# A change to a kernel

A Trainium2 kernel in raw Bass for eight cores. Each change is traced through the code before it is run; then its result is given, and at the end why.

## The inputs

From the reference program:

~~~python
D_MODEL = 1024
BATCH = 8
SEQ = 4096
DEPTH = 1
DEC_BATCH = 128
DEC_SEQ = 1
PAST_LEN = 16384
N_META = 16
MIX_WIDTH = D_MODEL
ATTN_WIDTH = MIX_WIDTH // 2
POOL_WIDTH = MIX_WIDTH - ATTN_WIDTH
HEAD_DIM = 64
N_HEADS = ATTN_WIDTH // HEAD_DIM
N_KV_HEADS = max(1, N_HEADS // 4)
GQA_GROUP = N_HEADS // N_KV_HEADS
WINDOW = 128
BLOCK = 128
SM_SCALE = HEAD_DIM ** -0.5
POOL_WINDOWS = (2, 4, 8, 16)
N_POOL_GROUPS = len(POOL_WINDOWS)
POOL_GROUP_WIDTH = POOL_WIDTH // N_POOL_GROUPS
POOL_STATE = max(POOL_WINDOWS) - 1
D_FF = ((8 * D_MODEL // 3 + 127) // 128) * 128
CONV_WIDTH = 3
CONV_STATE = CONV_WIDTH - 1
QKV_WIDTH = (N_HEADS + 2 * N_KV_HEADS) * HEAD_DIM
IN_WIDTH = QKV_WIDTH + POOL_WIDTH
RMS_EPS = 1e-6
F32 = jnp.float32
def setup_inputs(seed: int = 0) -> dict:
    key = jax.random.key(seed)
    ks = jax.random.split(key, 24)
    def nrm(k, shape, scale):
        return jax.random.normal(k, shape, F32) * scale
    def gain(k, shape):
        return 1.0 + nrm(k, shape, 0.05)
    return {
        'x_prompt': nrm(ks[0], (BATCH, SEQ, D_MODEL), 1.0),
        'x_sample': nrm(ks[1], (DEC_BATCH, DEC_SEQ, D_MODEL), 1.0),
        'cache_k': nrm(ks[2], (DEPTH, DEC_BATCH, WINDOW, N_KV_HEADS, HEAD_DIM), 1.0),
        'cache_v': nrm(ks[3], (DEPTH, DEC_BATCH, WINDOW, N_KV_HEADS, HEAD_DIM), 1.0),
        'state_pool': nrm(ks[4], (DEPTH, DEC_BATCH, POOL_STATE, POOL_WIDTH), 1.0),
        'state_conv': nrm(ks[5], (DEPTH, DEC_BATCH, CONV_STATE, 2 * D_FF), 1.0),
        'meta': nrm(ks[6], (N_META, D_MODEL), 1.0),
        'w_in': nrm(ks[7], (DEPTH, D_MODEL, IN_WIDTH), D_MODEL ** -0.5),
        'b_in': nrm(ks[8], (DEPTH, IN_WIDTH), 0.02),
        'sinks': nrm(ks[9], (DEPTH, N_HEADS), 1.0),
        'w_pool': nrm(ks[10], (DEPTH, N_POOL_GROUPS, POOL_GROUP_WIDTH, POOL_GROUP_WIDTH), POOL_GROUP_WIDTH ** -0.5),
        'pool_scale': 1.0 + nrm(ks[11], (DEPTH, POOL_WIDTH), 0.1),
        'g_attn_out': gain(ks[12], (DEPTH, ATTN_WIDTH)),
        'g_pool_out': gain(ks[13], (DEPTH, POOL_WIDTH)),
        'w_o': nrm(ks[14], (DEPTH, MIX_WIDTH, D_MODEL), MIX_WIDTH ** -0.5),
        'g_pre_mix': gain(ks[15], (DEPTH, D_MODEL)),
        'g_post_mix': gain(ks[16], (DEPTH, D_MODEL)),
        'g_pre_ffn': gain(ks[17], (DEPTH, D_MODEL)),
        'g_post_ffn': gain(ks[18], (DEPTH, D_MODEL)),
        'w_up': nrm(ks[19], (DEPTH, D_MODEL, 2 * D_FF), D_MODEL ** -0.5),
        'conv_w': nrm(ks[20], (DEPTH, CONV_WIDTH, 2 * D_FF), CONV_WIDTH ** -0.5),
        'conv_b': nrm(ks[21], (DEPTH, 2 * D_FF), 0.02),
        'w_down': nrm(ks[22], (DEPTH, D_FF, D_MODEL), D_FF ** -0.5),
    }
~~~

## The kernel

This version passes the check below. Parts that the changes do not touch are left out, as marked.

~~~python
import contextlib
import numpy as np
import concourse.bass as bass
import concourse.mybir as mybir
from concourse.bass_utils import run_bass_kernel_spmd
F32 = mybir.dt.float32
BF16 = mybir.dt.bfloat16
AF = mybir.ActivationFunctionType
ALU = mybir.AluOpType
AX = mybir.AxisListType
D = 1024
NIN = 1280
DFF = 2816
# ... lines 14 to 18 left out
HAL = 16
# ... lines 20 to 25 left out
class Banks:
    def __init__(self):
        self.freed_by = {}
    def claim(self, bank, sem, value):
        before = self.freed_by.get(bank)
        self.freed_by[bank] = (sem, value)
        return before
def build_program():
# ... lines 34 to 78 left out
    with contextlib.ExitStack() as top:
        t = Names()
        s = Names()
        def sb(stack, name, shape, dtype):
            return stack.enter_context(nc.sbuf_tensor(name, list(shape), dtype))
        def ring(stack, name, shape, dtype, n):
            return [sb(stack, "%s%d" % (name, i), shape, dtype) for i in range(n)]
        def sem(name):
            return top.enter_context(nc.semaphore(name))
        t.ps = top.enter_context(nc.psum_tensor("ps", [128, 8, 512], F32))
        t.ident_f = sb(top, "ident_f", [128, 128], F32)
# ... lines 90 to 92 left out
        t.stat = ring(top, "stat", [128, 8], F32, 8)
        W_up01 = sb(top, "W_up01", [128, 24576], BF16)
        W_in = sb(top, "W_in", [128, 8 * NIN], BF16)
# ... lines 96 to 98 left out
        t.W_in = W_in[:].rearrange("p (c n) -> p c n", c=8)
# ... lines 100 to 113 left out
        s.g_ev = sem("g_ev")
        s.g_mm = sem("g_mm")
        s.v_sb = sem("v_sb")
        s.v_mm = sem("v_mm")
# ... lines 118 to 120 left out
        s.qk = sem("qk")
        s.pt_sb = sem("pt_sb")
        s.pt_tr = sem("pt_tr")
        s.attn = sem("attn")
        s.pv = sem("pv")
# ... lines 126 to 133 stand in the diff
        s.z = sem("z")
        s.wo_mm = sem("wo_mm")
        s.d_kc = sem("d_kc")
# ... lines 137 to 159 left out
        s.u0 = sem("u0")
        s.z_mm = sem("z_mm")
        s.z0 = sem("z0")
        s.d_x = [sem("d_x0"), sem("d_x1")]
        s.a_sq = sem("a_sq")
        s.u_halo = sem("u_halo")
        s.scores = sem("scores")
        s.p_zero = sem("p_zero")
        s.sd = sem("sd")
# ... lines 169 to 174 stand in the diff
        s.g_sq = sem("g_sq")
        s.s_max = sem("s_max")
        s.s_exp = sem("s_exp")
# ... lines 178 to 181 left out
        s.a_ms = sem("a_ms")
        s.a_rstd = sem("a_rstd")
        s.rd = sem("rd")
# ... lines 185 to 191 stand in the diff
        s.d_win = [sem("d_win0"), sem("d_win1"), sem("d_win2"), sem("d_win3")]
        s.d_wo = [sem("d_wo0"), sem("d_wo1"), sem("d_wo2"), sem("d_wo3")]
        s.x_zero = sem("x_zero")
# ... lines 195 to 228 left out
        with contextlib.ExitStack() as s1:
            t.W_o = sb(s1, "W_o", [128, 8, D], BF16)
# ... lines 231 to 240 left out
            t.B = sb(s1, "B", [128, 8, 256], BF16)
# ... lines 242 to 259 left out
            t.rd = ring(s1, "rd", [128, 8], F32, 2)
            t.P = ring(s1, "P", [128, 4, 256], BF16, 2)
            t.PT = ring(s1, "PT", [128, 8, 128], BF16, 2)
            t.attn = ring(s1, "attn_sb", [128, 512], F32, 2)
            t.mix_in = ring(s1, "mix_in", [128, D], BF16, 2)
            t.mixT = sb(s1, "mixT", [128, 8, 128], BF16)
            t.z = ring(s1, "z", [128, D], F32, 2)
            t.q0T = sb(s1, "q_b0", [128, 4, 128], BF16)
            t.k0m = sb(s1, "k0m", [128, 16], BF16)
# ... lines 269 to 274 stand in the diff
            t.ws0 = sb(s1, "ws0", [128, 4, NS], F32)
            t.A0 = sb(s1, "A0", [128, 4, 32], F32)
            t.B0 = sb(s1, "B0", [128, 3, 32], F32)
# ... lines 278 to 356 left out
def bank(t, i):
    return t.ps[:, i, :]
def bank_bf(t, i):
    return t.ps[:, i, :].bitcast(BF16).rearrange("p (c t) -> p c t", c=8)
def mean_sq(e, t, s, st, out, in_, n, done):
    e.tensor_scalar(out=out, in0=in_, scalar1=1.0 / n, scalar2=EPS, op0=ALU.mult, op1=ALU.add).then_inc(done, 1)
# ... lines 363 to 378 stand in the diff
        return None, None
    return super_of(B) + 1, (B - 1) % 4
def norm_of_slot(p):
    B = ORD[p]
    return B + 8 if 0 < B <= 24 else None
def norm_after_slot(p):
    for n in range(p + 1, NSLOT):
        if norm_of_slot(n) is not None:
            return norm_of_slot(n) if norm_of_slot(p) is not None or p < 0 else None
    return None
# ... lines 389 to 397 stand in the diff
        if before:
            pe.wait_ge(before[0], before[1])
    def a_tr(a):
        pe.wait_ge(s.a_xb, a + 1)
        wait_bank(claim(TRB, s.a_xT, a + 1))
# ... lines 403 to 432 stand in the diff
        k0 = 240 if B == 0 else 0
        for g in range(2):
            wait_bank(claim(QKB[g], s.probs, 8 * p + 4 * half + 2 * g + 2))
# ... lines 436 to 448 left out
        ins.then_inc(s.qk, 1)
    def pt(p, half):
        pe.wait_ge(s.probs, 8 * p + 4 * half + 4)
        wait_bank(claim(PTB, s.pt_sb, 2 * p + half + 1))
        for n in range(8):
            ins = pe.transpose(out=bank_bf(t, PTB)[:, n, :], in_=t.P[half][:, n // 2, (n % 2) * 128:(n % 2 + 1) * 128],
                               identity=t.ident_b[:])
        ins.then_inc(s.pt_tr, 1)
    def pv(p):
        B = ORD[p]
        if B > 0:
            pe.wait_ge(s.v_sb, B)
        pe.wait_ge(s.pt_sb, 2 * p + 2)
        wait_bank(claim(PVB, s.attn, p + 1))
# ... lines 463 to 472 stand in the diff
        if B == 0:
            pe.wait_ge(s.dd0, 5)
            dd = t.dd0
        else:
            pe.wait_ge(s.dd, 4 * super_of(B))
# ... lines 478 to 504 stand in the diff
            wait_bank(claim(TRB, s.kt_sb, p + 1))
            for i in range(4):
                ins = pe.transpose(out=bank(t, TRB)[:, i * 128:(i + 1) * 128], in_=t.Kc[:, 4 * p + i, :], identity=t.ident_f[:])
            ins.then_inc(s.kt_tr, 1)
        elif p == 4:
# ... lines 510 to 512 left out
            wait_bank(claim(TRB, s.s_sb, 2))
# ... lines 514 to 517 left out
        elif p == 5:
            pe.wait_ge(s.s_sb, 2)
            wait_bank(claim(TRB, s.s_all, 1))
            pe.transpose(out=bank(t, TRB)[:, 0:128], in_=t.St[:], identity=t.ident_f[:]).then_inc(s.s_mm, 1)
# ... lines 522 to 559 left out
        ins = pe.transpose(out=bank(t, PTB)[:, i * 44:(i + 1) * 44], in_=t.cw_in[0:44, i, :], identity=t.ident_f[0:44, 0:44])
# ... lines 561 to 574 left out
    for i, c0 in enumerate((512, 0, 128, 256)):
# ... lines 576 to 580 left out
    for c in range(8):
        ins = pe.matmul(out=bank(t, 6)[:, 0:128], lhsT=t.W_in[:, c, 384:512], rhs=x0[:, c, :], start=(c == 0), stop=(c == 7))
    ins.then_inc(s.z_mm, 1)
    pe.wait_ge(s.cw_sb, 1)
    claim(PTB, s.z0, 1)
    for c in range(8):
        ins = pe.matmul(out=bank(t, PTB)[:, 0:256], lhsT=x0[:, c, :], rhs=t.W_in[:, c, 512:768], start=(c == 0), stop=(c == 7))
    ins.then_inc(s.z_mm, 1)
    claim(7, s.z0, 2)
# ... lines 590 to 596 stand in the diff
    for B in range(1, 5):
# ... lines 598 to 637 stand in the diff
        if a >= 2:
            act.wait_ge(s.a_tr, a - 1)
        act.activation(out=t.xb[a % 2][:], in_=t.x[a % 2][:], func=AF.Square, accum_out=t.ssq[a % 2][:, 0:1]).then_inc(s.a_sq, 1)
    def evacuate(sn, name):
        n = chunk_no(sn, name)
        ps = bank(t, st.ring[(sn, name)])
        act.wait_ge(s.g_mm, n + 1)
        if name == "k":
            out, bias, scale = t.kT[sn % 2][:, 128:640], t.fm[:, 4:5], 1.0
        elif name[0] == "q":
            i = int(name[1])
            out, bias, scale = t.qT[sn % 2][:, i, :], t.fmq[:, i:i + 1], 0.125
        else:
            g = int(name[1])
            act.wait_ge(s.u_halo, sn)
            out, bias, scale = t.uT[:, g, HAL:HAL + 512], t.fm[:, 6 + g:7 + g], 1.0
        act.activation(out=out, in_=ps, func=AF.Identity, bias=bias, scale=scale).then_inc(s.g_ev, 1)
    def exps(p, half, js):
        B = ORD[p]
        k0 = 240 if B == 0 else 112 if B == 1 else 0
        for j in js:
            act.wait_ge(s.scores, 4 * p + 2 * half + j + 1)
            for i in range(2):
                h = heads(half, j)[i]
# ... lines 662 to 669 stand in the diff
                               bias=t.nm[p % 2][:, h:h + 1], scale=1.0, accum_out=t.den[p % 2][:, h:h + 1]).then_inc(s.probs, 1)
    def sink_exp(p):
        act.wait_ge(s.sd, p + 1)
        act.activation(out=t.es[p % 2][:], in_=t.sd[p % 2][:], func=AF.Exp).then_inc(s.es, 1)
    def pt_evac(p):
        act.wait_ge(s.pt_tr, 2 * p + 2)
        if p > 0:
            act.wait_ge(s.pv, p)
        act.copy(out=t.PT[1][:], in_=bank_bf(t, PTB)).then_inc(s.pt_sb, 1)
    def f_sq_attn(p):
        act.wait_ge(s.attn, p + 1)
        if ORD[p] == 0:
            act.wait_ge(s.attn_s, 1)
        if p >= 2:
            act.wait_ge(s.g_tr, p - 1)
        act.activation(out=t.mix_in[p % 2][:, 0:512], in_=t.attn[p % 2][:], func=AF.Square,
                       accum_out=t.ssq[2 + p % 2][:, 0:1]).then_inc(s.f_sq, 1)
    def f_sq_pool(p):
# ... lines 688 to 703 stand in the diff
            act.copy(out=t.KT[:, p * 512:(p + 1) * 512], in_=bank(t, TRB)).then_inc(s.kt_sb, 1)
        elif p == 6:
            act.wait_ge(s.s_max, 1)
            act.activation(out=t.Pm[:], in_=t.Sall[:], func=AF.Exp, bias=t.sm[:, 2:3], scale=1.0, accum_out=t.sm[:, 3:4]).then_inc(s.s_exp, 1)
            act.activation(out=t.sm[:, 4:5], in_=t.sink_hb[:], func=AF.Exp, bias=t.sm[:, 2:3], scale=1.0).then_inc(s.s_exp, 1)
        elif p == 7:
            act.wait_ge(s.s_mm, 4)
            act.copy(out=t.PTs[:], in_=bank(t, TRB)[:, 0:128]).then_inc(s.s_pt, 1)
        elif p == 8:
            act.wait_ge(s.s_mm, 5)
            act.copy(out=t.OT[:], in_=bank(t, TRB)[:, 0:128]).then_inc(s.s_ot, 1)
# ... lines 715 to 729 left out
    for g in range(4):
        ps = bank(t, 3)[:, g * 128:(g + 1) * 128]
        act.activation(out=t.U0[:, g, 16:32], in_=ps[:, 112:128], func=AF.Identity, bias=t.fm[:, 6 + g:7 + g], scale=1.0).then_inc(s.u0, 1)
        act.activation(out=t.us0[:, g, :], in_=ps[:, 0:16], func=AF.Identity, bias=t.fm[:, 6 + g:7 + g], scale=1.0).then_inc(s.u0, 1)
    act.wait_ge(s.z_mm, 2)
    act.wait_ge(s.q0_zero, 1)
    ps = bank(t, 4)[:, 0:128]
    act.activation(out=t.kT[1][:, 0:128], in_=ps, func=AF.Identity, bias=t.fm[:, 4:5], scale=1.0).then_inc(s.k_halo, 1)
    act.activation(out=t.k0m[:], in_=ps[:, 112:128], func=AF.Identity, bias=t.fm[:, 4:5], scale=1.0)
    act.activation(out=t.k0f[:], in_=ps[:, 0:16], func=AF.Identity, bias=t.fm[:, 4:5], scale=1.0).then_inc(s.k0f, 1)
    for i in range(4):
        ps = bank(t, 6)[:, 0:128] if i == 3 else bank(t, 4)[:, 128 * (i + 1):128 * (i + 2)]
        if i == 3:
            act.wait_ge(s.z_mm, 3)
        act.activation(out=t.q0T[:, i, :], in_=ps, func=AF.Identity, bias=t.fmq[:, i:i + 1], scale=0.125)
        for g in range(2):
# ... lines 746 to 752 stand in the diff
    exps(0, 0, (0, 1))
    exps(0, 1, (0, 1))
# ... lines 755 to 786 stand in the diff
        ins.then_inc(s.dve, 1)
        dve.wait_ge(s.dve, st.dve)
    def a_mean(a):
        dve.wait_ge(s.a_sq, a + 1)
        mean_sq(dve, t, s, st, t.stat[a % 2][:, 0:1], t.ssq[a % 2][:, 0:1], D, s.a_ms)
    def a_scale(a):
        dve.wait_ge(s.a_rstd, a + 1)
        dve.tensor_scalar(out=t.xb[a % 2][:], in0=t.x[a % 2][:], scalar1=t.stat[a % 2][:, 1:2], scalar2=None,
                          op0=ALU.mult).then_inc(s.a_xb, 1)
    def a_evac(a):
# ... lines 797 to 799 left out
        else:
            sn, bi = super_of(a), (a - 1) % 4
            if sn > 2:
                dve.wait_ge(s.v_mm, 4 * (sn - 2))
            out = t.xT[sn % 2][:, :, bi * 128:(bi + 1) * 128]
# ... lines 805 to 811 stand in the diff
            step(dve.tensor_tensor(out=t.kv_out[:, 128:256], in0=ps[:, 128:256], in1=t.b_v[:], op=ALU.add))
            step(dve.tensor_tensor(out=t.kv_out[:, 0:128], in0=ps[:, 0:128], in1=t.b_k[:], op=ALU.add))
            dve.tensor_copy(out=t.v[B % 12][:], in_=t.kv_out[:, 128:256]).then_inc(s.v_sb, 1)
        else:
            dve.tensor_tensor(out=t.v[B % 12][:], in0=ps[:, 0:128], in1=t.b_v[:], op=ALU.add).then_inc(s.v_sb, 1)
    def score(p, half, j):
        B = ORD[p]
        k0 = 240 if B == 0 else 112 if B == 1 else 0
        h = heads(half, j)[0]
        dve.wait_ge(s.qk, 2 * p + half + 1)
# ... lines 822 to 824 left out
        step(dve.tensor_reduce(out=t.mx[p % 2][:, h:h + 2], in_=bank(t, QKB[j]).rearrange("p (i k) -> p i k", i=2)[:, :, k0:256],
                               axis=AX.X, op=ALU.max))
        dve.scalar_tensor_tensor(out=t.nm[p % 2][:, h:h + 2], in0=t.mx[p % 2][:, h:h + 2], scalar=-1.0, in1=t.nsink[:, h:h + 2],
                                 op0=ALU.mult, op1=ALU.min).then_inc(s.scores, 1)
# ... lines 829 to 833 left out
    def recip(p):
        dve.wait_ge(s.probs, 8 * p + 8)
        dve.wait_ge(s.es, p + 1)
        step(dve.tensor_tensor(out=t.den[p % 2][:], in0=t.den[p % 2][:], in1=t.es[p % 2][:], op=ALU.add))
        dve.reciprocal(out=t.rd[p % 2][:], in_=t.den[p % 2][:]).then_inc(s.rd, 1)
    def pt_evac(p):
        dve.wait_ge(s.pt_tr, 2 * p + 1)
        if p > 0:
            dve.wait_ge(s.pv, p)
        dve.tensor_copy(out=t.PT[0][:], in_=bank_bf(t, PTB)).then_inc(s.pt_sb, 1)
    def attn(p):
# ... lines 845 to 851 stand in the diff
        if ORD[p] == 0:
            dve.wait_ge(s.d_attns, 128)
            dve.wait_ge(s.attn, p + 1)
            dve.tensor_copy(out=t.attn[p % 2][0:NS, :], in_=t.attn0[0:NS, :]).then_inc(s.attn_s, 1)
    def diff(sn, idx):
        w = 4 * (sn - 1) + idx
        g = GROUP_ORDER[idx]
        dve.wait_ge(s.win_sum, w + 1)
        if idx == 0 and sn > 2:
            dve.wait_ge(s.pool_mm, POS[4 * (sn - 2)] + 1)
        dve.scalar_tensor_tensor(out=t.dd[sn % 2][:, g, :], in0=t.win[w % 3][:, HAL:HAL + 512], scalar=1.0 / POOL_W[g],
                                 in1=t.uT[:, g, HAL:HAL + 512], op0=ALU.mult, op1=ALU.subtract).then_inc(s.dd, 1)
# ... lines 864 to 876 stand in the diff
            dve.wait_ge(s.wo_mm, 2 * p)
        dve.tensor_copy(out=t.mixT[:], in_=bank_bf(t, TRB)).then_inc(s.mixT, 1)
    def g_mean(p):
        q = t.ssq[4 + p % 2]
        dve.wait_ge(s.g_sq, 2 * p + 2)
        step(dve.tensor_tensor(out=q[:, 2:3], in0=q[:, 0:1], in1=q[:, 1:2], op=ALU.add))
        mean_sq(dve, t, s, st, t.stat[4 + p % 2][:, 0:1], q[:, 2:3], D, s.g_ms)
    def z_out(p):
        dve.wait_ge(s.g_rstd, p + 1)
        for half in range(2):
            dve.scalar_tensor_tensor(out=t.z[p % 2][:, half * 512:(half + 1) * 512], in0=bank(t, st.ring[("wo", p, half)]),
                                     scalar=t.stat[4 + p % 2][:, 1:2], in1=t.g_post_mix_bc[:, half * 512:(half + 1) * 512],
                                     op0=ALU.mult, op1=ALU.mult).then_inc(s.z, 1)
    def sample(p):
        if p == 3:
            dve.wait_ge(s.q0z, 8)
            dve.wait_ge(s.k0f, 1)
            dve.tensor_tensor(out=t.qk0[:].rearrange("p (h b) -> p h b", b=NS), in0=t.q0z[:],
                              in1=t.k0f[:].unsqueeze(1).to_broadcast([128, 8, NS]), op=ALU.mult).then_inc(s.qk0, 1)
# ... lines 896 to 974 left out
    dve.tensor_scalar(out=t.nsink[:], in0=t.sink_bc[:], scalar1=-1.0, scalar2=None, op0=ALU.mult).then_inc(s.fm, 1)
    dve.wait_ge(s.row_tr, 2)
    dve.tensor_copy(out=t.cwb[:].rearrange("p c i -> p i c"), in_=bank(t, PTB)[:, 0:176].rearrange("p (i c) -> p i c", i=4)).then_inc(s.cw_sb, 1)
    dve.tensor_tensor(out=t.W_pool[:].rearrange("p g e -> p (g e)"), in0=t.wp_in[:], in1=t.ps_bc[:], op=ALU.mult).then_inc(s.wpool, 1)
    step(dve.tensor_copy(out=t.b_k[:], in_=t.b_kvu[:, 0:128]))
    dve.wait_ge(s.wpool, 1)
# ... lines 981 to 987 stand in the diff
    norm(6)
    norm(7)
    norm(8)
    for B in range(1, 5):
        v_evac(B)
    dve.wait_ge(s.fm, 3)
    for half in range(2):
# ... lines 995 to 1000 left out
    for g in range(4):
        dve.wait_ge(s.sum0, (1, 2, 3, 4)[g])
        src = (t.A0, t.B0, t.C0, t.E0)[g]
        step(dve.tensor_tensor(out=t.d0[:], in0=src[:, 16:32] if g == 3 else src[:, 0, 16:32], in1=t.cinv[:, g, :], op=ALU.mult))
        dve.tensor_tensor(out=t.dd0[:, g, 112:128], in0=t.d0[:], in1=t.U0[:, g, 16:32], op=ALU.subtract).then_inc(s.dd0, 1)
        dve.wait_ge(s.dd0, g + 1)
    a_mean(9)
# ... lines 1008 to 1060 stand in the diff
    return 16 * sum(2 if ORD[x] == 0 else 1 for x in range(p % 2, p + 1, 2))
def mix_pool(pool, d, t, s, st):
    def step(ins):
        st.pl += 1
        ins.then_inc(s.pl, 1)
        pool.wait_ge(s.pl, st.pl)
# ... lines 1067 to 1069 left out
    def a_pow(a):
        pool.wait_ge(s.a_ms, a + 1)
        power(t.stat[a % 2][:, 1:2], t.stat[a % 2][:, 0:1], 1, s.a_rstd)
    def f_pow(p):
        pool.wait_ge(s.f_ms, p + 1)
        power(t.stat[2 + p % 2][:, 2:4], t.stat[2 + p % 2][:, 0:2], 2, s.f_rstd)
    def g_pow(p):
        pool.wait_ge(s.g_ms, p + 1)
        power(t.stat[4 + p % 2][:, 1:2], t.stat[4 + p % 2][:, 0:1], 1, s.g_rstd)
    def store(p):
        B = ORD[p]
        z = t.z[p % 2]
        pool.wait_ge(s.z, 2 * p + 2)
        if B == 0:
            pool.wait_ge(s.d_fillb, 32)
            pool.dma_start(out=d.x1[0:NS, :], in_=z[0:NS, :], accum_op=ALU.add).then_inc(s.d_z[p % 2], 16)
            pool.dma_start(out=d.x1[112:128, :], in_=z[112:128, :], accum_op=ALU.add).then_inc(s.d_z[p % 2], 16)
        else:
            sn = super_of(B)
            pool.wait_ge(s.d_fill[sn % 2], 16 * ((sn + 1) // 2))
            pool.dma_start(out=d.y_prompt[(B - 1) * 128:B * 128, :], in_=z[:], accum_op=ALU.add).then_inc(s.d_z[p % 2], 16)
    def sums(sn, idx):
        g = GROUP_ORDER[idx]
        w = 4 * (sn - 1) + idx
        pool.wait_ge(s.g_ev, chunk_no(sn, "u%d" % g) + 1)
# ... lines 1095 to 1097 left out
        R, X = t.win[w % 3], t.win_tmp
        src = t.uT[:, g, :]
        for k in range(g + 1):
            dst = R if (g - k) % 2 == 0 else X
            lo, sh = (1, 3, 7, 15)[k], 1 << k
            ins = pool.tensor_tensor(out=dst[:, lo:528], in0=src[:, lo:528], in1=src[:, lo - sh:528 - sh], op=ALU.add)
            if k == g:
                ins.then_inc(s.win_sum, 1)
                pool.wait_ge(s.win_sum, w + 1)
            else:
# ... lines 1108 to 1114 stand in the diff
        pool.wait_ge(s.win_sum, 4 * (sn - 1))
        pool.tensor_copy(out=t.uT[:, :, 0:HAL], in_=t.uT[:, :, 512:512 + HAL]).then_inc(s.u_halo, 1)
    def load_up(q):
        j0, j1 = WUP_GROUPS[q]
        for hv in range(2):
            c0, c1 = hv * DFF + j0 * 128, hv * DFF + j1 * 128
            pool.dma_start(out=t.W_up[q][:, :, hv, :], in_=d.w_up[:, c0:c1].rearrange("(c p) n -> p c n", p=128)).then_inc(s.d_wup[q], 16)
# ... lines 1122 to 1125 left out
    pool.memset(t.P[0][:], 0.0).then_inc(s.p_zero, 1)
    pool.memset(t.P[1][:], 0.0).then_inc(s.p_zero, 1)
# ... lines 1128 to 1130 left out
    pool.wait_ge(s.u0, 8)
# ... lines 1132 to 1134 left out
    pool.tensor_tensor(out=t.B0[:, :, 3:32], in0=t.A0[:, 1:4, 3:32], in1=t.A0[:, 1:4, 1:30], op=ALU.add).then_inc(s.sum0, 1)
    pool.wait_ge(s.sum0, 2)
    pool.tensor_tensor(out=t.C0[:, :, 7:32], in0=t.B0[:, 1:3, 7:32], in1=t.B0[:, 1:3, 3:28], op=ALU.add).then_inc(s.sum0, 1)
    pool.wait_ge(s.sum0, 3)
    pool.tensor_tensor(out=t.E0[:, 15:32], in0=t.C0[:, 1, 15:32], in1=t.C0[:, 1, 7:24], op=ALU.add).then_inc(s.sum0, 1)
# ... lines 1140 to 1145 left out
    sums(1, 0)
    sums(1, 1)
    a_pow(9)
    sums(1, 2)
    for p in range(NSLOT):
        sn, bi = next_super(p)
# ... lines 1152 to 1184 stand in the diff
            pool.wait_ge(s.v_sb, 32)
            pool.dma_start(out=d.k_prompt, in_=t.kv_out[:, 0:128]).then_inc(s.out_p, 16)
# ... lines 1187 to 1194 stand in the diff
    def load_x(a):
        if a >= 2:
            sp.wait_ge(s.a_xb, a - 1)
# ... lines 1198 to 1209 left out
    sp.dma_start(out=t.ident_f[:], in_=d.c_ident).then_inc(s.d_ident, 16)
# ... lines 1211 to 1277 left out
MINI = NWIN * 4
# ... lines 1279 to 1282 left out
GV = ((0, 1), (2, 3))
# ... lines 1284 to 1294 left out
def ffn_pe(pe, t, s, st):
    claim = st.banks.claim
    for b in range(8):
        claim(b, s.bar, 5)
    def norm_tr(n):
        M = norm_rows(n)
        pe.wait_ge(s.n_xb, n + 1)
        before = claim(TR2[n % 2], s.n_xT, n + 1)
# ... lines 1303 to 1307 left out
    def up(w, j):
# ... lines 1309 to 1312 left out
        for hv in range(2):
            bk = GV[k % 2][hv]
            before = claim(bk, s.conv, 4 * k + 3 + hv)
# ... lines 1316 to 1320 left out
    def down(w, i):
        n = 4 * w + i
        M = tail_rows(n)
        for half in range(2):
            bk = tail_banks(n)[half]
            before = claim(bk, s.t_y, 2 * n + half + 1)
# ... lines 1327 to 1335 left out
    def mini_up():
        for m in range(2):
            k = NWIN * NJ + m
            for hv in range(2):
                bk = GV[k % 2][hv]
                before = claim(bk, s.m_conv, 2 * m + hv + 1)
# ... lines 1342 to 1347 left out
    def mini_down():
        pe.wait_ge(s.a_mul, NWIN * NJ + 2)
        for half in range(2):
            bk = tail_banks(MINI)[half]
            before = claim(bk, s.t_y, 2 * MINI + half + 1)
# ... lines 1353 to 1359 left out
    for w in range(NWIN):
        if w == LAST:
            for q in range(11):
                pe.wait_ge(s.d_sc, 16 * (q + 1))
                before = claim(TR2[q % 2], s.sc_sb, q + 1)
# ... lines 1365 to 1385 left out
    for q in range(11):
        before = claim(TR2[q % 2], s.tm_sb, q + 1)
# ... lines 1388 to 1395 left out
def ffn_act(act, t, s):
    def norm_sq(n):
        M = norm_rows(n)
# ... lines 1399 to 1401 left out
        act.activation(out=t.xb2[0:M, :], in_=t.x1_in[0:M, n % 2, :], func=AF.Square,
                       accum_out=t.ssq2[n % 4][0:M, 0:1]).then_inc(s.n_sq, 1)
# ... lines 1404 to 1417 left out
    def tail_sq(n):
        M = tail_rows(n)
        if n >= 2:
            act.wait_ge(s.d_y[n % 2], 16 * (n // 2))
        for half in range(2):
# ... lines 1423 to 1457 left out
def ffn_dve(dve, t, s, st):
    def norm_scale(n):
        M = norm_rows(n)
# ... lines 1461 to 1465 left out
    def norm_evac(n):
        M = norm_rows(n)
# ... lines 1468 to 1482 left out
    def tail(n):
        M = tail_rows(n)
# ... lines 1485 to 1492 left out
        for half in range(2):
# ... lines 1494 to 1496 left out
    def mini_conv(m, hv):
        ch = hv * NJ + 11 * m
        P = mini_bank(t, m, hv)
        S = t.sc_sb2[:, ch:ch + 11, :].rearrange("p j (b i) -> p j i b", i=2)
        C = t.cc[m][hv][:, 0:352].rearrange("p (j n) -> p j n", j=11)
        X = t.tap_m[:]
        def weight(i, n):
            return t.cwb[:, ch:ch + 11, i].unsqueeze(2).to_broadcast([128, 11, n])
        def step(ins):
            st.dve += 1
            ins.then_inc(s.dve, 1)
            dve.wait_ge(s.dve, st.dve)
        dve.wait_ge(s.m_up, 2 * m + hv + 1)
        dve.wait_ge(s.a_mul, NWIN * NJ - 1 + m)
        step(dve.tensor_tensor(out=C, in0=P[:, :, 2:MCOLS], in1=weight(2, 32), op=ALU.mult))
# ... lines 1512 to 1554 left out
def ffn_pool(pool, d, t, s, st):
    def norm_power(n):
        M = norm_rows(n)
# ... lines 1558 to 1560 left out
    def tail_power(n):
        M = tail_rows(n)
# ... lines 1563 to 1565 left out
    def store(n):
        M = tail_rows(n)
        y = t.ytmp[n % 2]
        pool.wait_ge(s.t_y, 2 * n + 2)
        if n == MINI:
            pool.wait_ge(s.d_ys, 16)
            pool.dma_start(out=d.y_prompt[SEQ - 16:SEQ, :], in_=y[0:16, :], accum_op=ALU.add).then_inc(s.d_y[n % 2], 16)
            pool.dma_start(out=d.y_sample, in_=y[16:32, :], accum_op=ALU.add).then_inc(s.d_y[n % 2], 16)
        else:
            if n % 4 == 3:
                pool.wait_ge(s.n_xb, MINI + 1 if n == MINI - 1 else n + 2)
            r = WOUT * (n // 4) + 128 * (n % 4)
            pool.dma_start(out=d.y_prompt[r:r + M, :], in_=y[0:M, :], accum_op=ALU.add).then_inc(s.d_y[n % 2], 16)
# ... lines 1579 to 1587 left out
    for hv in range(2):
        c0, c1 = hv * DFF + j0 * 128, hv * DFF + j1 * 128
# ... lines 1590 to 1622 left out
def ffn_sp(sp, d, t, s, st):
    def load_norm(n):
        if n >= 2:
            sp.wait_ge(s.n_xb, n - 1)
        M = norm_rows(n)
# ... lines 1628 to 1691 left out
def kernel(x_prompt, x_sample, cache_k, cache_v, state_pool, state_conv, meta,
# ... lines 1693 to 1726 left out
    R = res.results
# ... lines 1728 to 1738 left out
    return tuple(np.ascontiguousarray(o, dtype=np.float32) for o in outs)
~~~

## The check

Each version is built for the chip and then run in the instruction-level simulator with its race detector on. The run must end, and the outputs must be finite and agree with the reference within bounds. A version can fail by a data race, a semaphore race, a deadlock, NaN or inf, wrong values, a read of memory that it has not written, or a refusal by the build. The simulator fills memory that was never written with NaN and refuses most reads of bytes that still belong to an earlier tile.

## Change 1, to the kernel above

~~~diff
--- before.py
+++ after.py
@@ -126,8 +126,9 @@
         s.dd0 = sem("dd0")
         s.dd = sem("dd")
         s.wpool = sem("wpool")
-        s.mix_in = sem("mix_in")
+        s.mix_p = sem("mix_p")
         s.pool_mm = sem("pool_mm")
+        s.mix_a = sem("mix_a")
         s.mixT = sem("mixT")
         s.g_tr = sem("g_tr")
         s.wo_ready = sem("wo_ready")
@@ -169,6 +170,7 @@
         s.es = sem("es")
         s.attn_s = sem("attn_s")
         s.f_sq = sem("f_sq")
+        s.f_rstd = sem("f_rstd")
         s.d_hb = sem("d_hb")
         s.d_new = sem("d_new")
         s.d_z = [sem("d_z0"), sem("d_z1")]
@@ -185,7 +187,6 @@
         s.d_attns = sem("d_attns")
         s.win_sum = sem("win_sum")
         s.f_ms = sem("f_ms")
-        s.f_rstd = sem("f_rstd")
         s.g_ms = sem("g_ms")
         s.g_rstd = sem("g_rstd")
         s.d_sbias = sem("d_sbias")
@@ -269,6 +270,7 @@
             t.k0f = sb(s1, "k0f", [128, 16], F32)
             t.q0z = sb(s1, "q0z", [128, 8, NS], F32)
             t.qk0 = sb(s1, "qk0", [128, 128], F32)
+            t.meta_rows = sb(s1, "meta_rows", [128, 1], F32)
             t.v0 = sb(s1, "v_b0", [128, 128], BF16)
             t.U0 = sb(s1, "U0", [128, 4, 32], F32)
             t.us0 = sb(s1, "us0", [128, 4, NS], F32)
@@ -363,16 +365,21 @@
 ORD = list(range(1, 13)) + [0] + list(range(13, 33))
 POS = {B: p for p, B in enumerate(ORD)}
 NSLOT = len(ORD)
-CHUNKS = ("k", "q0", "q1", "q2", "q3", "u3", "u2", "u1", "u0")
-PARTS = (("k", "q0", "q1"), ("q2", "q3", "u3"), ("u2", "u1", "u0"))
+FIRST_CHUNKS = ("k", "q0", "q1", "q2", "q3", "u3", "u2", "u1", "u0")
+CHUNKS = ("k", "q0", "q1", "u3", "u2", "u1", "u0", "q2", "q3")
+PARTS = ((("k",), ("q0",), ("q1",)), (("u3",), ("u2",), ("u1",)), (("u0",), ("v1",), ("q2",)), (("q3",), ("v2", "v3"), ("v4",)))
 GROUP_ORDER = (3, 2, 1, 0)
 TRB, PTB, PVB = 0, 5, 6
 QKB = (3, 4)
 RING = (1, 2, 7)
+WOB = (1, 2)
+PARTB = (2, PTB, 7)
 def super_of(B):
     return (B - 1) // 4 + 1
 def chunk_no(s, name):
-    return 9 * (s - 1) + CHUNKS.index(name)
+    return 9 * (s - 1) + (FIRST_CHUNKS if s == 1 else CHUNKS).index(name)
+def v_column(B):
+    return 128 if B > 4 and (B - 1) % 4 == 2 else 0
 def next_super(p):
     B = ORD[p]
     if B == 0 or super_of(B) == 8:
@@ -389,9 +396,13 @@
 def heads(half, j):
     return (4 * j + 2 * half, 4 * j + 2 * half + 1)
 def ring_bank(st, key, sem, value):
-    bk = RING[len(st.ring) % 3]
+    return take_bank(st, key, RING[len(st.ring) % 3], sem, value)
+def take_bank(st, key, bk, sem, value):
     st.ring[key] = bk
     return bk, st.banks.claim(bk, sem, value)
+def parts_of(p):
+    sn, bi = next_super(p)
+    return (sn, ((), (), ())) if sn is None else (sn, PARTS[bi])
 def mix_pe(pe, t, s, st):
     claim = st.banks.claim
     def wait_bank(before):
@@ -403,30 +414,35 @@
         for c in range(8):
             ins = pe.transpose(out=bank_bf(t, TRB)[:, c, :], in_=t.xb[a % 2][:, c * 128:(c + 1) * 128], identity=t.ident_b[:])
         ins.then_inc(s.a_tr, 1)
-    def project(sn, name):
+    def project(sn, name, bk=None):
         c0 = {"k": 512}.get(name) if name == "k" else 128 * int(name[1]) + (768 if name[0] == "u" else 0)
         n = chunk_no(sn, name)
         pe.wait_ge(s.a_xT, 4 * sn + 1)
-        bk, before = ring_bank(st, (sn, name), s.g_ev, n + 1)
+        bk, before = ring_bank(st, (sn, name), s.g_ev, n + 1) if bk is None else take_bank(st, (sn, name), bk, s.g_ev, n + 1)
         wait_bank(before)
         for c in range(8):
             ins = pe.matmul(out=bank(t, bk), lhsT=t.W_in[:, c, c0:c0 + 128], rhs=t.xT[sn % 2][:, c, :], start=(c == 0), stop=(c == 7))
         ins.then_inc(s.g_mm, 1)
-    def values(B):
+    def values(B, bk=None):
         sn, bi = super_of(B), (B - 1) % 4
         pe.wait_ge(s.a_xT, B + 1)
-        bk, before = ring_bank(st, ("v", B), s.v_sb, B)
-        wait_bank(before)
+        if bi == 2 and B > 4:
+            st.ring[("v", B)] = bk
+            claim(bk, s.v_sb, B)
+        else:
+            bk, before = ring_bank(st, ("v", B), s.v_sb, B) if bk is None else take_bank(st, ("v", B), bk, s.v_sb, B)
+            wait_bank(before)
         c0, c1 = (512, 768) if B == 32 else (640, 768)
+        v0 = v_column(B)
         for c in range(8):
-            ins = pe.matmul(out=bank(t, bk)[:, 0:c1 - c0], lhsT=t.xT[sn % 2][:, c, bi * 128:(bi + 1) * 128], rhs=t.W_in[:, c, c0:c1],
+            ins = pe.matmul(out=bank(t, bk)[:, v0:v0 + c1 - c0], lhsT=t.xT[sn % 2][:, c, bi * 128:(bi + 1) * 128], rhs=t.W_in[:, c, c0:c1],
                             start=(c == 0), stop=(c == 7))
         ins.then_inc(s.v_mm, 1)
     def qk(p, half):
         B = ORD[p]
         if B > 0:
             sn, bi = super_of(B), (B - 1) % 4
-            pe.wait_ge(s.g_ev, 9 * (sn - 1) + 5)
+            pe.wait_ge(s.g_ev, chunk_no(sn, ("q1", "q3")[half]) + 1)
             pe.wait_ge(s.k_halo, sn)
         if p == 0:
             pe.wait_ge(s.d_bias, 16)
@@ -463,10 +479,10 @@
         for half in range(2):
             for n in range(4):
                 h = heads(half, n // 2)[n % 2]
-                for kb in range(2):
+                for kb in (1,) if B == 0 else (0, 1):
                     v = t.v0 if B == 0 or B + kb == 1 else t.v[(B - 1 + kb) % 12]
                     ins = pe.matmul(out=bank(t, PVB)[:, h * 64:(h + 1) * 64], lhsT=t.PT[half][:, 2 * n + kb, :],
-                                    rhs=v[:, (h // 4) * 64:(h // 4 + 1) * 64], start=(kb == 0), stop=(kb == 1))
+                                    rhs=v[:, (h // 4) * 64:(h // 4 + 1) * 64], start=(kb == 0 or B == 0), stop=(kb == 1))
         ins.then_inc(s.pv, 1)
     def pool_mm(p):
         B = ORD[p]
@@ -478,27 +494,28 @@
             dd = t.dd[super_of(B) % 2][:, :, ((B - 1) % 4) * 128:((B - 1) % 4 + 1) * 128]
         if p == 0:
             pe.wait_ge(s.wpool, 1)
-        wait_bank(claim(PVB, s.mix_in, 2 * p + 2))
+        wait_bank(claim(PVB, s.mix_p, p + 1))
         for g in range(4):
             ins = pe.matmul(out=bank(t, PVB)[:, g * 128:(g + 1) * 128], lhsT=dd[:, g, :], rhs=t.W_pool[:, g, :], start=True, stop=True)
         ins.then_inc(s.pool_mm, 1)
     def e_tr(p):
-        pe.wait_ge(s.mix_in, 2 * p + 2)
+        pe.wait_ge(s.mix_a, p + 1)
+        pe.wait_ge(s.mix_p, p + 1)
         wait_bank(claim(TRB, s.mixT, p + 1))
         for c in range(8):
             ins = pe.transpose(out=bank_bf(t, TRB)[:, c, :], in_=t.mix_in[p % 2][:, c * 128:(c + 1) * 128], identity=t.ident_b[:])
         ins.then_inc(s.g_tr, 1)
-    def wo(p):
-        pe.wait_ge(s.mixT, p + 1)
-        if p == 0:
+    def wo(p, half):
+        if half == 0:
+            pe.wait_ge(s.mixT, p + 1)
+        if p == 0 and half == 0:
             pe.wait_ge(s.wo_ready, 8)
-        for half in range(2):
-            bk, before = ring_bank(st, ("wo", p, half), s.z, 2 * p + half + 1)
-            wait_bank(before)
-            for c in range(8):
-                ins = pe.matmul(out=bank(t, bk), lhsT=t.mixT[:, c, :], rhs=t.W_o[:, c, half * 512:(half + 1) * 512],
-                                start=(c == 0), stop=(c == 7))
-            ins.then_inc(s.wo_mm, 1)
+        bk, before = take_bank(st, ("wo", p, half), WOB[half], s.z, 2 * p + half + 1)
+        wait_bank(before)
+        for c in range(8):
+            ins = pe.matmul(out=bank(t, bk), lhsT=t.mixT[:, c, :], rhs=t.W_o[:, c, half * 512:(half + 1) * 512],
+                            start=(c == 0), stop=(c == 7))
+        ins.then_inc(s.wo_mm, 1)
     def sample(p):
         if p < 4:
             pe.wait_ge(s.d_kc, 16)
@@ -590,7 +607,7 @@
     for c in range(8):
         ins = pe.matmul(out=bank(t, 7), lhsT=x0[:, c, :], rhs=t.W_in[:, c, 768:1280], start=(c == 0), stop=(c == 7))
     ins.then_inc(s.z_mm, 1)
-    for i, name in enumerate(CHUNKS):
+    for i, name in enumerate(FIRST_CHUNKS):
         project(1, name)
         if i % 2 == 1:
             a_tr(5 + i // 2)
@@ -598,40 +615,36 @@
         values(B)
     qk(0, 0)
     qk(0, 1)
+    qk(1, 0)
     for p in range(NSLOT):
-        sn, bi = next_super(p)
-        parts = ((), (), ())
-        if sn is not None:
-            if bi < 3:
-                parts = tuple((name,) for name in PARTS[bi])
-            else:
-                parts = ((4 * sn - 3, 4 * sn - 2), (4 * sn - 1,), (4 * sn,))
+        sn, parts = parts_of(p)
         def part(i):
             for x in parts[i]:
-                if bi < 3:
-                    project(sn, x)
+                if x[0] == "v":
+                    values(4 * (sn - 1) + int(x[1]), PARTB[i])
                 else:
-                    values(x)
-        if p + 1 < NSLOT:
-            qk(p + 1, 0)
+                    project(sn, x, PARTB[i])
         pt(p, 0)
         part(0)
         pt(p, 1)
-        part(1)
+        if p > 0:
+            wo(p - 1, 0)
+        pv(p)
+        sample(p)
+        if p > 0:
+            wo(p - 1, 1)
         if p + 1 < NSLOT:
             qk(p + 1, 1)
-        if p > 0:
-            e_tr(p - 1)
-        pv(p)
-        if p > 0:
-            wo(p - 1)
+        pool_mm(p)
+        part(1)
         if norm_of_slot(p) is not None:
             a_tr(norm_of_slot(p))
         part(2)
-        pool_mm(p)
-        sample(p)
-    e_tr(NSLOT - 1)
-    wo(NSLOT - 1)
+        if p + 2 < NSLOT:
+            qk(p + 2, 0)
+        e_tr(p)
+    wo(NSLOT - 1, 0)
+    wo(NSLOT - 1, 1)
 def mix_act(act, d, t, s, st):
     def a_sq(a):
         act.wait_ge(s.d_x[a % 2], 16 * (a // 2 + 1 + (a % 2 == 0)))
@@ -662,8 +675,6 @@
                 n = 2 * j + i
                 if p > 0 and j == 0 and i == 0:
                     act.wait_ge(s.pt_tr, 2 * (p - 1) + half + 1)
-                if B == 0 and j == 0 and i == 0:
-                    act.wait_ge(s.p_zero, 2 + half + 1)
                 if p == 0 and j == 0 and i == 0:
                     act.wait_ge(s.p_zero, half + 1)
                 act.activation(out=t.P[half][:, n, k0:256], in_=bank(t, QKB[j])[:, i * 256 + k0:(i + 1) * 256], func=AF.Exp,
@@ -688,16 +699,19 @@
         act.wait_ge(s.pool_mm, p + 1)
         act.activation(out=t.mix_in[p % 2][:, 512:1024], in_=bank(t, PVB), func=AF.Square,
                        accum_out=t.ssq[2 + p % 2][:, 1:2]).then_inc(s.f_sq, 1)
-    def g_sq(p):
-        if p == 1:
+    def mix_in_pool(p):
+        act.wait_ge(s.f_rstd, p + 1)
+        act.activation(out=t.mix_in[p % 2][:, 512:1024], in_=bank(t, PVB), func=AF.Copy,
+                       scale=t.stat[2 + p % 2][:, 3:4]).then_inc(s.mix_p, 1)
+    def g_sq(p, half):
+        if p == 1 and half == 0:
             act.wait_ge(s.d_hb, 128)
             act.wait_ge(s.d_new, 48)
-        if p >= 2:
+        if p >= 2 and half == 0:
             act.wait_ge(s.d_z[p % 2], z_dmas(p - 2))
-        for half in range(2):
-            act.wait_ge(s.wo_mm, 2 * p + half + 1)
-            act.activation(out=t.z[p % 2][:, half * 512:(half + 1) * 512], in_=bank(t, st.ring[("wo", p, half)]), func=AF.Square,
-                           accum_out=t.ssq[4 + p % 2][:, half:half + 1]).then_inc(s.g_sq, 1)
+        act.wait_ge(s.wo_mm, 2 * p + half + 1)
+        act.activation(out=t.z[p % 2][:, half * 512:(half + 1) * 512], in_=bank(t, st.ring[("wo", p, half)]), func=AF.Square,
+                       accum_out=t.ssq[4 + p % 2][:, half:half + 1]).then_inc(s.g_sq, 1)
     def sample(p):
         if p < 4:
             act.wait_ge(s.kt_tr, p + 1)
@@ -746,7 +760,7 @@
             gs = slice(64 * g, 64 * g + 64)
             act.activation(out=t.q0z[gs, 4 * g + i, :], in_=ps[gs, 0:16], func=AF.Identity, bias=t.fm[gs, i:i + 1],
                            scale=1.0).then_inc(s.q0z, 1)
-    for i, name in enumerate(CHUNKS):
+    for i, name in enumerate(FIRST_CHUNKS):
         evacuate(1, name)
         if i % 2 == 1:
             a_sq(5 + i // 2)
@@ -755,32 +769,32 @@
     sink_exp(0)
     a_sq(9)
     for p in range(NSLOT):
-        sn, bi = next_super(p)
-        names = PARTS[bi] if sn is not None and bi < 3 else ()
+        sn, parts = parts_of(p)
+        def part(i):
+            for x in parts[i]:
+                if x[0] != "v":
+                    evacuate(sn, x)
+        if p + 1 < NSLOT:
+            exps(p + 1, 0, (0, 1))
+        pt_evac(p)
+        part(0)
         if p > 0:
-            f_sq_pool(p - 1)
-        if p + 1 < NSLOT:
-            exps(p + 1, 0, (0,))
-        if names:
-            evacuate(sn, names[0])
-        pt_evac(p)
-        if p + 1 < NSLOT:
-            exps(p + 1, 0, (1,))
-        if names:
-            evacuate(sn, names[1])
+            g_sq(p - 1, 0)
+        if norm_after_slot(p) is not None:
+            a_sq(norm_after_slot(p))
+        sample(p)
+        f_sq_attn(p)
+        if p > 0:
+            g_sq(p - 1, 1)
+        f_sq_pool(p)
         if p + 1 < NSLOT:
             exps(p + 1, 1, (0, 1))
             sink_exp(p + 1)
-        f_sq_attn(p)
-        if p > 0:
-            g_sq(p - 1)
-        if norm_after_slot(p) is not None:
-            a_sq(norm_after_slot(p))
-        if names:
-            evacuate(sn, names[2])
-        sample(p)
-    f_sq_pool(NSLOT - 1)
-    g_sq(NSLOT - 1)
+        part(1)
+        mix_in_pool(p)
+        part(2)
+    g_sq(NSLOT - 1, 0)
+    g_sq(NSLOT - 1, 1)
 def mix_dve(dve, t, s, st):
     def step(ins):
         st.dve += 1
@@ -805,7 +819,7 @@
         dve.tensor_copy(out=out, in_=bank_bf(t, TRB)).then_inc(s.a_xT, 1)
     def v_evac(B):
         dve.wait_ge(s.v_mm, B)
-        ps = bank(t, st.ring[("v", B)])
+        ps = bank(t, st.ring[("v", B)])[:, v_column(B):]
         if B > 12:
             dve.wait_ge(s.pv, POS[B - 11] + 1)
         if B == 32:
@@ -845,7 +859,7 @@
         dve.wait_ge(s.pv, p + 1)
         dve.wait_ge(s.rd, p + 1)
         if p >= 2:
-            dve.wait_ge(s.mix_in, 2 * (p - 1))
+            dve.wait_ge(s.mix_a, p - 1)
         dve.tensor_tensor(out=t.attn[p % 2][:].rearrange("p (h e) -> p h e", h=8),
                           in0=bank(t, PVB).rearrange("p (h e) -> p h e", h=8),
                           in1=t.rd[p % 2][:].unsqueeze(2).to_broadcast([128, 8, 64]), op=ALU.mult).then_inc(s.attn, 1)
@@ -864,13 +878,10 @@
     def f_mean(p):
         dve.wait_ge(s.f_sq, 2 * p + 2)
         mean_sq(dve, t, s, st, t.stat[2 + p % 2][:, 0:2], t.ssq[2 + p % 2][:, 0:2], 512, s.f_ms)
-    def mix_in(p):
-        m = t.mix_in[p % 2]
+    def mix_in_attn(p):
         dve.wait_ge(s.f_rstd, p + 1)
-        dve.tensor_scalar(out=m[:, 0:512], in0=t.attn[p % 2][:], scalar1=t.stat[2 + p % 2][:, 2:3], scalar2=None,
-                          op0=ALU.mult).then_inc(s.mix_in, 1)
-        dve.tensor_scalar(out=m[:, 512:1024], in0=bank(t, PVB), scalar1=t.stat[2 + p % 2][:, 3:4], scalar2=None,
-                          op0=ALU.mult).then_inc(s.mix_in, 1)
+        dve.tensor_scalar(out=t.mix_in[p % 2][:, 0:512], in0=t.attn[p % 2][:], scalar1=t.stat[2 + p % 2][:, 2:3], scalar2=None,
+                          op0=ALU.mult).then_inc(s.mix_a, 1)
     def mixT(p):
         dve.wait_ge(s.g_tr, p + 1)
         if p > 0:
@@ -981,7 +992,8 @@
     dve.wait_ge(s.z_mm, 4)
     dve.tensor_tensor(out=t.z0[:, 0:256], in0=bank(t, PTB)[:, 0:256], in1=t.b_kvu[:, 0:256], op=ALU.add).then_inc(s.z0, 1)
     dve.wait_ge(s.z0, 1)
-    dve.tensor_copy(out=t.v0[:], in_=t.z0[:, 128:256])
+    step(dve.tensor_reduce(out=t.meta_rows[:], in_=t.ident_f[:, 112:128], axis=AX.X, op=ALU.add))
+    dve.tensor_scalar(out=t.v0[:], in0=t.z0[:, 128:256], scalar1=t.meta_rows[:], scalar2=None, op0=ALU.mult)
     dve.wait_ge(s.z_mm, 5)
     dve.tensor_tensor(out=t.z0[:, 256:768], in0=bank(t, 7), in1=t.b_kvu[:, 256:768], op=ALU.add).then_inc(s.z0, 1)
     norm(5)
@@ -1008,53 +1020,51 @@
     diff(1, 0)
     diff(1, 1)
     for p in range(NSLOT):
-        sn, bi = next_super(p)
+        sn, parts = parts_of(p)
         B = ORD[p]
-        nxt = p + 1 < NSLOT
-        recip(p)
-        if p >= 2:
-            z_out(p - 2)
-        if p > 0:
-            f_mean(p - 1)
-        pt_evac(p)
-        if nxt:
+        bi = (B - 1) % 4 if B > 0 else None
+        def part(i):
+            for x in parts[i]:
+                if x[0] == "v":
+                    v_evac(4 * (sn - 1) + int(x[1]))
+        if p + 1 < NSLOT:
             score(p + 1, 0, 0)
             score(p + 1, 0, 1)
+        pt_evac(p)
+        if p > 0:
+            mixT(p - 1)
         if norm_of_slot(p) is not None:
             a_scale(norm_of_slot(p))
+        recip(p)
+        if p == 0:
+            diff(1, 2)
+        if bi == 0:
+            diff(super_of(B), 3)
+        attn(p)
+        sample(p)
+        if sn is not None and bi == 2:
+            diff(sn, 0)
+        if sn is not None and bi == 3:
+            diff(sn, 1)
+            diff(sn, 2)
         if p > 0:
-            mix_in(p - 1)
-        if nxt:
+            g_mean(p - 1)
+        if p + 1 < NSLOT:
             score(p + 1, 1, 0)
-        if p > 0:
-            mixT(p - 1)
-        if nxt:
             score(p + 1, 1, 1)
             sink_diff(p + 1)
-        if sn is not None and bi == 3:
-            for x in range(4 * sn - 3, 4 * sn):
-                v_evac(x)
-        attn(p)
-        if B > 0 and (B - 1) % 4 == 0:
-            diff(super_of(B), 2)
-            diff(super_of(B), 3)
-        if sn is not None and bi == 3:
-            diff(sn, 0)
+        f_mean(p)
+        if p > 0:
+            z_out(p - 1)
+        mix_in_attn(p)
+        part(1)
         if norm_of_slot(p) is not None:
             a_evac(norm_of_slot(p))
-        if sn is not None and bi == 3:
-            v_evac(4 * sn)
-            diff(sn, 1)
         if norm_after_slot(p) is not None:
             a_mean(norm_after_slot(p))
-        if p > 0:
-            g_mean(p - 1)
-        sample(p)
+        part(2)
     last = NSLOT - 1
-    f_mean(last)
-    mix_in(last)
     mixT(last)
-    z_out(last - 1)
     g_mean(last)
     z_out(last)
 def z_dmas(p):
@@ -1108,7 +1118,7 @@
                 step(ins)
             src = dst
     def halos(sn):
-        pool.wait_ge(s.g_ev, chunk_no(sn - 1, "u0") + 1)
+        pool.wait_ge(s.g_ev, 9 * (sn - 1))
         pool.wait_ge(s.qk, 2 * (POS[4 * sn - 7] + 1))
         pool.tensor_copy(out=t.kT[sn % 2][:, 0:128], in_=t.kT[(sn - 1) % 2][:, 512:640]).then_inc(s.k_halo, 1)
         pool.wait_ge(s.dd, 4 * (sn - 1))
@@ -1152,33 +1162,30 @@
         B = ORD[p]
         if p == 0:
             sums(1, 3)
-        if p >= 2:
-            store(p - 2)
         if p > 0:
-            f_pow(p - 1)
-        if B > 0 and (B - 1) % 4 == 0 and super_of(B) > 1:
-            sums(super_of(B), 3)
-        if sn is not None and bi == 3:
-            sums(sn, 0)
-            sums(sn, 1)
-            sums(sn, 2)
-        if p == 13:
-            pool.wait_ge(s.attn_s, 1)
-        if 13 <= p < 15:
-            load_up(p - 13)
+            g_pow(p - 1)
+        f_pow(p)
+        if p > 0:
+            store(p - 1)
+        if norm_after_slot(p) is not None:
+            a_pow(norm_after_slot(p))
+        if sn is not None:
+            if bi == 0:
+                halos(sn)
+            elif bi == 1:
+                sums(sn, 0)
+            elif bi == 2:
+                sums(sn, 1)
+                sums(sn, 2)
+            else:
+                sums(sn, 3)
+        if 12 <= p < 14:
+            if p == 12:
+                pool.wait_ge(s.attn_s, 1)
+            load_up(p - 12)
         if B == 29:
             pool.wait_ge(s.v_mm, 32)
             load_up(2)
-        if p == POS[0] - 1:
-            for half in range(2):
-                pool.wait_ge(s.pt_tr, 2 * p + half + 1)
-                pool.memset(t.P[half][:], 0.0).then_inc(s.p_zero, 1)
-        if norm_after_slot(p) is not None:
-            a_pow(norm_after_slot(p))
-        if p > 0:
-            g_pow(p - 1)
-        if sn is not None and bi == 0:
-            halos(sn)
         if p == POS[30]:
             pool.wait_ge(s.pp_sb, 1)
             pool.dma_start(out=d.pool_prompt, in_=t.pp_sb[0:15, :]).then_inc(s.out_p, 16)
@@ -1187,8 +1194,6 @@
             pool.dma_start(out=d.v_prompt, in_=t.kv_out[:, 128:256]).then_inc(s.out_p, 16)
             st.out_p += 3
     last = NSLOT - 1
-    f_pow(last)
-    store(last - 1)
     g_pow(last)
     store(last)
 def mix_sp(sp, d, t, s, st):
~~~

### Trace

1. Diff, in order.
 - Semaphores: `mix_in` splits into `mix_a` (DVE) and `mix_p` (ACT); `f_rstd` moves.
 - SBUF: new `meta_rows` [128,1] F32.
 - Constants: `CHUNKS` reordered, `FIRST_CHUNKS` for super 1, `PARTS` now four triples; `WOB=(1,2)`, `PARTB=(2,5,7)`; `v_column`, `take_bank`, `parts_of`.
 - PE: `project`/`values` take a bank; `qk` waits per half; `pv` drops kb 0 for B=0; `wo` is split by half; slot order is new.
 - ACT: the `p_zero` wait for B=0 goes, `mix_in_pool` is added, `g_sq` is split.
 - DVE: `v_evac` reads from `v_column`; `v0` is masked; slot order is new.
 - Pool: `halos` wait rewritten, P memsets at POS[0]-1 removed, `load_up` moves to slots 12 and 13, sums move.

2. Chunk counts. For sn=2 the evacuations run k, q0, q1 (bi 0), u3, u2, u1 (bi 1), u0, q2 (bi 2), q3 (bi 3): values 10 to 18, matching `chunk_no(...)+1`. `halos(sn)` waits for 9*(sn-1), which now means q3 instead of u0. Does `qk` half 0 need only q1? The line `t.q0z[gs, 4 * g + i, :]` puts heads i and 4+i in tile i. Half 0 has heads 0,1,4,5, so tiles 0 and 1; half 1 has tiles 2 and 3. The waits for q1 and q3 are right, in both orders.

3. B=0 without zeroed P. At p=12, `exps` writes columns 240:256; columns 0:240 keep finite values from p=11. `pv` uses kb=1 only, which covers keys 128:256, so stale 128:240 meets rows 0:112 of `v0`. `meta_rows` sums `ident_f[:, 112:128]`: 1 on rows 112 to 127, 0 elsewhere. Those products are zero. `step` orders the reduce before its use as a scalar, and `dve.wait_ge(s.row_tr, 2)` follows PE transposes that read `ident_f`, so it is loaded. The mask also suits B=1, whose P starts at 112.

4. `mix_in`. ACT's Square over 512:1024 feeds `f_sq`, then `f_ms`, then `f_rstd`; `mix_in_pool` waits for `s.f_rstd, p + 1` before overwriting with Copy and a [128,1] scale, an operand ACT takes. DVE fills 0:512. `e_tr` waits for both `mix_a` and `mix_p`, each with one incrementing engine. PVB passes `attn` p+1, then `mix_p` p+1, to the next `pv`.

5. Does the new order deadlock? Slot p=0: `qk(1,0)` precedes the loop and waits for probs 6 and 8. DVE scores (1,0), ACT runs `exps(1,0)`, both evacuate PT, PE runs `pv(0)`, `qk(1,1)`, `pool_mm(0)`. The last needs dd 4: DVE issues `diff(1,2)` and `diff(1,3)` before `attn(0)`, and Pool's `sums(1,3)` comes first in its slot. Then `f_sq_pool`, `exps(1,1)`, `part(1)`, `mix_in_pool`, `e_tr(0)`.
 A middle slot, p=4 (B=5): `part(0)` takes bank 2 after z_out(2), issued by DVE in slot 3; `wo(3,1)` takes it after ACT evacuates k. DVE has `g_mean(3)` before `f_mean(4)`, and Pool has `g_pow(3)` before `f_pow(4)`. `halos(3)` needs dd 8, from `diff(2,3)` in this slot.
 p=12 (B=0): parts are empty, `attn_s` follows `attn(12)`, then `load_up(0)`.
 Last, p=32: no qk; the tail does mixT, wo, g_sq, z_out. No cycle appears on printed lines; parts of `sample`, `score` and `sums` are left out.

6. Pooling windows. Window w+3 reuses w's buffer: `sums(sn,3)` at bi 3 follows `diff(sn,0)` issued at bi 2. The guard in 1095 to 1097 is left out. u3 evacuates at bi 1 behind `u_halo`, which waits for dd 4*(sn-1), so `uT` is safe.

7. Bank 5 in slots with bi=3, first p=3 (B=4, sn=2). `part(1)` is `("v2","v3")`, both in PARTB[1]=5. `values(6,5)` waits for pt_sb 8, writes columns 0:128 and increments `v_mm` to 6 on its last matmul. `values(7,5)` takes the branch `if bi == 2 and B > 4`: `claim(bk, s.v_sb, B)` discards the previous entry and no `wait_bank` follows. PE then runs eight matmuls into columns 128:256 of bank 5, ending with v_mm 7.
 On DVE, `v_evac(6)` waits for `s.v_mm, 6` only and reads bank 5 columns 0:128. Nothing makes it wait for v_mm 7, and nothing makes PE wait for v_sb 6.

8. Is there another edge that separates them? Before `v_evac(6)`, DVE has `mix_in_attn(3)` behind f_rstd 4, which goes back to `pool_mm(3)`, issued before `part(1)`. The `score(4,1,*)` calls go back to `qk(4,1)`, also earlier. PE's only further wait in `values(7)` is `s.a_xT, 8`, met before. So the DVE read and PE writes are unordered. A slow f_rstd chain would usually let v3 finish first, but that is timing, not an edge.

9. Do disjoint columns excuse it? The bytes differ, and the v2 group is complete, so start=True for v3 clears only bits and keeps the data. But the PSUM page of the Trainium skill states that a TensorE write and a VectorE access to one bank and quadrant at the same time collide even at disjoint columns, and asks for semaphores by bank. Both accesses span all 128 partitions, so every quadrant is shared. `pv` and `pool_mm` also pack groups in a bank, but each increments once, after all groups. The pattern recurs for every sn from 2 to 8.

10. Remaining places. v1 (bank 5) and v4 (bank 7) use `take_bank` with `wait_bank`. The next `pt(4,0)` waits for v_sb 7. B=32 writes 256 columns from column 0 of bank 7, inside the bank. `v` reuse is guarded by `s.pv, POS[B - 11] + 1`.

11. Weighing. Waits, counts, masking and slot orders hold on the printed lines. The one fault is the v2/v3 pair in bank 5: PE writes while DVE may read, with no order between them. A detector that works from semaphore order and counts bank conflicts should report it first at p=3. If it compares bytes only, the version would probably pass. The forecast is a data race as a PSUM bank conflict.

Verdict before the run: it fails with a data race (chance of passing: 32 in 100).

### Result

The version failed with a data race.

~~~text
PsumBankConflict: PSUM bank conflict (core 0): DVE READ(ps) and the earlier PE WRITE(ps) both use PSUM bank 5, partitions 0-31, and nothing orders them: the earlier instruction is PE instruction #681 and engine DVE is only synchronized with PE instructions through #673.
Prior Instruction I-907 :  PE Matmult out=[dt.float32@ps_set+2688:[[4096, 128], [1, 128]]] in=[dt.bfloat16@W_in_set+9600:[[10240, 128], [1, 128]], dt.bfloat16@xT0_set+3840:[[4096, 128], [1, 128]]] start_tensor_calc=False stop_tensor_calc=True tile_size=(128, 128) tile_position=(0, 0)  update:S[v_mm]++1
Current Instruction I-6451 : DVE TensorTensor out=[dt.bfloat16@v6_set:[[128, 128], [1, 128]]] in=[dt.float32@ps_set+2560:[[4096, 128], [1, 128]], dt.float32@b_v_set:[[128, 128], [1, 128]]] op=AluOpType.add  update:S[v_sb]++1
~~~

## Trying a fix

Steps 7 to 9 found this. DVE's read I-6451 writes `v6_set`, so it is `v_evac(6)`; PE's I-907 is the last matmul of `values(7)`, in bank 5. The DVE wait must count `v_mm` 7, since PE fills that bank twice.

~~~diff
--- before.py
+++ after.py
@@ -819,5 +819,5 @@
         dve.tensor_copy(out=out, in_=bank_bf(t, TRB)).then_inc(s.a_xT, 1)
     def v_evac(B):
-        dve.wait_ge(s.v_mm, B)
+        dve.wait_ge(s.v_mm, B + 1 if B > 4 and (B - 1) % 4 == 1 else B)
         ps = bank(t, st.ring[("v", B)])[:, v_column(B):]
         if B > 12:
~~~

The read of v2 now starts after v3's last matmul, for every super from 2 to 8. `values(7)` waits only for `a_xT` 8, not for `v_sb` 6, so the longer wait closes no cycle. The next user of bank 5 still waits for `v_sb` 7, behind both reads. No count or space changes. The remaining risk is a second fault in the reordered slots or in left-out guards that the first report hid. Chance of passing: 80 in 100.

The patched version passed the check.

The run confirms that the raised wait gives the detector its missing order and that the first report hid no other fault that the check finds; the patched version was not run on a chip. It cures the fault. It gives up the overlap of v2's evacuation with v3's matmuls. A `wait_bank` for v3 on PE would be another place to mend. The forecast's "No count or space changes" is false of the wait: v2's goes from `B` to `B + 1`; the increments stay.

## Why change 1 failed

The rule that decides the case stands on the PSUM page of the Trainium skill: accesses of two engines to one bank and quadrant have to be ordered, disjoint columns included. On a chip an overlap raises `PSUM_COLLISION` and mostly returns wrong read data; whether it overlaps on a given run is timing (not run). Before the change, each block took a ring bank through `ring_bank` and `wait_bank`.

The trace in hindsight. The trace's forecast was right, and by the real cause. Step 7 decided it, and steps 8 and 9 rightly ruled out another edge and the disjoint-column excuse.

Step 2 is false in part: "which now means q3 instead of u0". `halos(2)` waits for 9, the end of super 1, whose `FIRST_CHUNKS` still end with u0; q3 is right only from `halos(3)` on.

The result settles step 11's doubt about a byte-only detector: it compares banks. The patched version's pass agrees with step 5, which leans on left-out parts of `sample`, `score` and `sums`, and with step 6, whose guard is left out. Step 8's "would usually" is a timing guess.

To carry over. When a change packs two matmul groups into one PSUM bank and quadrant and skips the bank wait for the second, check that something orders the read of the first group against the matmuls of the second, even where the columns are disjoint: for example, the reader waits for the last matmul of the second group, or the second group waits for that read.
